# A change to a kernel

A Trainium2 kernel in Tile. Each change is traced through the code before it is run; then its result is given, and at the end why.

## The inputs

From the reference program:

~~~python
D_MODEL = 1024
BATCH = 1
SEQ = 1024
DEPTH = 1
DEC_BATCH = 8
DEC_SEQ = 8
PAST_LEN = 4096
PAGE_SIZE = 128
ATT_WIDTH = D_MODEL // 2
HEAD_DIM = 64
N_HEADS = ATT_WIDTH // HEAD_DIM
DILATED_BRANCHES = ((128, 1), (512, 4), (2048, 16))
MAX_WINDOW = max(w for w, _ in DILATED_BRANCHES)
NUM_BUCKETS = 32
MAX_DISTANCE = MAX_WINDOW
POOL_WIDTH = D_MODEL - ATT_WIDTH
POOL_WINDOWS = (2, 4, 8, 16)
N_POOL_GROUPS = len(POOL_WINDOWS)
POOL_GROUP = POOL_WIDTH // N_POOL_GROUPS
POOL_CTX = max(POOL_WINDOWS) - 1
D_FF = 4 * D_MODEL
N_ADA = 6
EPS = 1e-6
NEG_INF = -1e30
kernel_name = "hymba_dilated_pool_adaln_decoder_step"
_drawn_inputs = setup_inputs
def setup_inputs(seed: int = 0) -> dict:
    key = jax.random.key(seed)
    ks = jax.random.split(key, 20)
    nrm = jax.random.normal
    wb = min(MAX_WINDOW, PAST_LEN)
    d_in = 3 * ATT_WIDTH + POOL_WIDTH
    return {
        "x_prompt": nrm(ks[0], (BATCH, SEQ, D_MODEL), jnp.float32),
        "x_sample": nrm(ks[1], (DEC_BATCH, DEC_SEQ, D_MODEL), jnp.float32),
        "c_prompt": nrm(ks[2], (BATCH, D_MODEL), jnp.float32),
        "c_sample": nrm(ks[3], (DEC_BATCH, D_MODEL), jnp.float32),
        "cache_k": nrm(ks[4], (DEPTH, DEC_BATCH, wb, N_HEADS, HEAD_DIM), jnp.float32),
        "cache_v": nrm(ks[5], (DEPTH, DEC_BATCH, wb, N_HEADS, HEAD_DIM), jnp.float32),
        "state_pool": nrm(ks[6], (DEPTH, DEC_BATCH, POOL_CTX, POOL_WIDTH), jnp.float32),
        "w_ada": nrm(ks[7], (DEPTH, D_MODEL, N_ADA * D_MODEL), jnp.float32) * (0.5 * D_MODEL ** -0.5),
        "b_ada": 0.01 * nrm(ks[8], (DEPTH, N_ADA * D_MODEL), jnp.float32),
        "norm1_g": 1.0 + 0.05 * nrm(ks[9], (DEPTH, D_MODEL), jnp.float32),
        "norm2_g": 1.0 + 0.05 * nrm(ks[10], (DEPTH, D_MODEL), jnp.float32),
        "w_in": nrm(ks[11], (DEPTH, D_MODEL, d_in), jnp.float32) * D_MODEL ** -0.5,
        "q_norm_g": 1.0 + 0.05 * nrm(ks[12], (DEPTH, HEAD_DIM), jnp.float32),
        "k_norm_g": 1.0 + 0.05 * nrm(ks[13], (DEPTH, HEAD_DIM), jnp.float32),
        "rel_bias": 0.5 * nrm(ks[14], (NUM_BUCKETS, N_HEADS), jnp.float32),
        "w_pool": nrm(ks[15], (DEPTH, N_POOL_GROUPS, POOL_GROUP, POOL_GROUP), jnp.float32) * POOL_GROUP ** -0.5,
        "pool_scale": 1.0 + 0.1 * nrm(ks[16], (DEPTH, POOL_WIDTH), jnp.float32),
        "w_out": nrm(ks[17], (DEPTH, D_MODEL, D_MODEL), jnp.float32) * D_MODEL ** -0.5,
        "w_up": nrm(ks[18], (DEPTH, D_MODEL, D_FF), jnp.float32) * D_MODEL ** -0.5,
        "w_down": nrm(ks[19], (DEPTH, D_FF, D_MODEL), jnp.float32) * D_FF ** -0.5,
    }
def setup_inputs(seed=0):
    import zlib
    import numpy as np
    out = dict(_drawn_inputs(seed))
    spreads = {}
    factors = {'b_ada': 3.399, 'q_norm_g': 23.656, 'rel_bias': 4.047, 'pool_scale': 2.713, 'norm2_g': 2.7}
    for name, (base, spread) in spreads.items():
        noise = np.random.default_rng([zlib.crc32(name.encode()), seed]).standard_normal(out[name].shape)
        drawn = base * np.exp(spread * noise) if base else spread * noise
        out[name] = __import__('jax').numpy.asarray(drawn.astype(out[name].dtype))
    for name, factor in factors.items():
        out[name] = (out[name] * factor).astype(out[name].dtype)
    return out
~~~

## The kernel

This version passes the check below. Parts that the changes do not touch are left out, as marked.

~~~python
import itertools
import math
from contextlib import ExitStack
import numpy as np
import concourse.bass as bass
import concourse.tile as tile
from concourse import mybir
from concourse._compat import with_exitstack
F32 = mybir.dt.float32
F32R = mybir.dt.float32r
AF = mybir.ActivationFunctionType
ALU = mybir.AluOpType
PSUM = bass.MemoryType.PSUM
P = 128
D = 1024
KD = D // P
SEQ = 1024
NB = 8
TS = 8
NS = NB * TS
T = SEQ + NS
H = 8
E = 64
HP = H // 2
DFF = 4096
NFF = DFF // P
WB = 2048
NEAR = 512
NFAR = 96 * TS
NKEY = NFAR + NEAR
KCH = 5
EPS = 1e-6
BIG = -1e30
GOFF = WB + TS - 1
GLEN = 2312
FLEN = 15 * 96
GREP = 16
# ... lines 38 to 43 stand in the diff
def body(ctx: ExitStack, tc: tile.TileContext, i, o):
    nc = tc.nc
    mm = nc.tensor.matmul
    V = nc.vector
    S = nc.scalar
    G = nc.gpsimd
    def f(ap):
        return ap.bitcast(F32)
    const = ctx.enter_context(tc.tile_pool(name="const", bufs=1))
    pools = {"": tc.alloc_tile_pool(name="psum1", bufs=8, space=PSUM)}
    wpool = ctx.enter_context(tc.tile_pool(name="wpool", bufs=3))
    def ps(name, tag="ps"):
        return pools[""].tile([P, 512], F32, tag=tag, name=name, bufs=PSB[tag])
    cpk = const.tile([P, NCPK], F32, tag="cpk", name="cpk")
    nc.sync.dma_start(cpk, i["cpk"])
    def part(name):
        c0, shape = CPK[name]
        n = math.prod(shape)
        v = cpk[:, c0:c0 + n]
        if len(shape) == 2:
            v = v.rearrange("p (a b) -> p a b", b=shape[1])
        return v
    cT, bT, g1T, g2T, qkg, ident, ones, sel, selb, pscT, rcnt = (part(n) for n in CPK)
    gq = const.tile([P, 1], F32, tag="gq", name="gq")
    V.tensor_scalar_mul(gq, qkg[:, 0:1], E ** -0.5)
# ... lines 69 to 71 left out
    S.activation(cs[:, :, 0:9], cT, AF.Silu)
    warm = const.tile([P, 1], F32, tag="warm", name="warm")
    S.activation(warm, cs[:, 0, 0:1], AF.Ln, bias=1.0, scale=0.0)
    aT = const.tile([P, 48, 9], F32, tag="aT", name="aT")
    def ada_load(r, hf, k, pool, tag, bufs):
        t = pool.tile([P, 2, 512], F32, tag=tag, name=f"wa{r}_{hf}_{k}", bufs=bufs)
        src = i["w_ada"][k * P:(k + 1) * P, r * 2048:(r + 1) * 2048].rearrange("p (s c) -> p s c", s=2)
        nc.sync.dma_start(t, src[:, :, hf * 512:(hf + 1) * 512])
        return t
    def ada_mm(pa, k, t):
        for g in range(4):
            ins = mm(pa[32 * g:32 * g + 32, :256], cs[:, k, :], t[:, g // 2, (g % 2) * 256:(g % 2 + 1) * 256],
                     start=(k == 0), stop=(k == KD - 1))
        return ins
    def ada_end(r, hf, pa):
        sb = (wpool if r else nat_pool).tile([P, 256], F32, tag="tmp" if r else "nat", name=f"adas{r}_{hf}", bufs=2 if r else NNAT)
        act = S.copy(sb, pa[:, :256])
        pt = ps(f"pat{r}_{hf}")
        for j in range(2):
            nc.tensor.transpose(pt[:, j * P:(j + 1) * P], sb[:, j * P:(j + 1) * P], ident)
        for j in range(2):
            src = pt[:, j * P:(j + 1) * P].rearrange("p (s q c) -> p s q c", s=2, c=32)[:, :, :, 0:9]
            idx = aT[:, r * 16:(r + 1) * 16, :].rearrange("p (s h q j) c -> p s h q j c", s=2, h=2, q=2)
            bb = bT[:, r * 16:(r + 1) * 16].rearrange("p (s h q j) -> p s h q j", s=2, h=2, q=2)[:, :, hf, :, j]
            V.tensor_tensor(idx[:, :, hf, :, j, :], src, bb.unsqueeze(3).to_broadcast([P, 2, 2, 9]), ALU.add)
        return act
    def ada_steps():
        done = None
        for r in (1, 2):
            for hf in range(2):
                pa = ps(f"pa{r}_{hf}")
                for k in range(KD):
                    ada_mm(pa, k, ada_load(r, hf, k, wpool, "raw", NRAW))
# ... lines 105 to 109 left out
    def newton(r, v, t):
        V.scalar_tensor_tensor(t, r, -0.5, r, ALU.mult, ALU.mult)
        V.tensor_tensor(t, t, v, ALU.mult)
        V.scalar_tensor_tensor(r, t, 1.5, r, ALU.add, ALU.mult)
    def rsqrt(r, v, t):
        S.activation(t, v, AF.Ln)
        S.activation(r, t, AF.Exp, scale=-0.5)
        newton(r, v, t)
    def split_w(raw, name, eng=V):
        hi = wpool.tile([P, 1024], F32R, tag="wf", name=f"{name}h", bufs=NWF)
        lo = wpool.tile([P, 1024], F32R, tag="wf", name=f"{name}l", bufs=NWF)
        S.copy(hi, raw)
        eng.tensor_sub(lo, raw, f(hi))
        return hi, lo
    def load_w(src, name, eng=V):
        raw = wpool.tile([P, 1024], F32, tag="raw", name=f"{name}r", bufs=NRAW)
        nc.sync.dma_start(raw, src)
        return split_w(raw, name, eng)
    def bs_seq(tile3, lo, nk=4):
        return tile3[:, lo:lo + nk, 1:9].unsqueeze(3).to_broadcast([P, nk, NB, TS])
    nat_pool = tc.alloc_tile_pool(name="nat", bufs=NNAT, side="left")
    def nat(name, dt=F32):
        return nat_pool.tile([P, T], dt, tag="nat", name=name)
    side = tc.alloc_tile_pool(name="side", bufs=1, side="right")
    h1_pool = tc.alloc_tile_pool(name="h1", bufs=1, side="right")
    xts = []
    for k in range(KD):
        xt = nat(f"x{k}")
        nc.sync.dma_start(xt, i["xT"][k])
        xts.append(xt)
    gscr = tc.dram_tile([H, GREP, GLEN], F32, name="gscr")
    fscr = tc.dram_tile([H, FLEN], F32, name="fscr")
    rbias = const.tile([32, H], F32, tag="rbias", name="rbias")
    nc.sync.dma_start(rbias, i["rel_bias"])
    lm = nat_pool.tile([P, 1024], F32, tag="nat", name="lm")
    G0 = [(32 * n, c0, min(1024, GLEN + FLEN - c0)) for n, c0 in enumerate(range(0, GLEN + FLEN, 1024))]
    ohs = []
    for r0, c0, n in G0:
        oh = wpool.tile([32, 1024], F32, tag="wf", name=f"oh{c0}", bufs=NWF)
        nc.sync.dma_start(oh[:, :n], i["onehot"][:, c0:c0 + n])
        nc.sync.dma_start(lm[r0:r0 + H, :n], i["logmult"][:, c0:c0 + n])
        ohs.append(oh)
    wa0 = {(0, k): ada_load(0, 0, k, *(((wpool, "raw", NRAW), (nat_pool, "nat", NNAT))[k // 4])) for k in range(KD)}
    xs = nat_pool.tile([P, KD, NB, TS], F32, tag="nat", name="xs")
    acc = nat("acc1")
    for k in range(KD):
        if k == 0:
            S.activation(acc, xts[0], AF.Square)
        else:
            sq = wpool.tile([P, T], F32, tag="tmp", name=f"xsq{k}", bufs=2)
            act = S.activation(sq, xts[k], AF.Square)
# ... lines 161 to 172 stand in the diff
        for c in half:
            ln = S.activation(tv[:, c], vv[:, c], AF.Ln)
        with tc.issue_after(ln.ins):
            for c in half:
                S.activation(rstd[:, c], tv[:, c], AF.Exp, scale=-0.5)
        for c in half:
            newton(rstd[:, c], vv[:, c], tv[:, c])
        return ins
    fb = wpool.tile([P, 1024], F32, tag="wf", name="fb", bufs=NWF)
    pgs = []
    for d0 in (0, 512):
        pg = ps(f"pg{d0}")
        for (r0, c0, n), oh in zip(G0, ohs):
            if n > d0:
                w = min(512, n - d0)
                pe = mm(pg[r0:r0 + H, :w], rbias, oh[:, d0:d0 + w], start=True, stop=True)
                pgs.append((pg, slice(r0, r0 + H), d0, w))
    with tc.issue_after(act.ins):
        for pg, r, d0, w in pgs:
            S.copy(fb[r, d0:d0 + w], pg[r, :w])
    pa = ps("pa0_0")
    with tc.issue_after(pe.ins):
        pe = ada_mm(pa, 0, wa0[0, 0])
    with tc.issue_after(pe.ins):
        pe = rstd_of(acc, rstd1, CHUNKS, "n1")
# ... lines 198 to 200 left out
    def gemm(outs, wh, wl, xh, xl, chunks, nk, ks=None):
        for k in (range(nk) if ks is None else ks):
            kw = slice(k * P, (k + 1) * P)
            st, sp = k == 0, k == nk - 1
            for pt, (c0, n) in zip(outs, chunks):
                mm(pt[:, :n], wh[:, kw], xh(k, c0, n), start=st, stop=False)
            for pt, (c0, n) in zip(outs, chunks):
                mm(pt[:, :n], wl[:, kw], xh(k, c0, n), start=False, stop=False)
            for pt, (c0, n) in zip(outs, chunks):
                mm(pt[:, :n], wh[:, kw], xl(k, c0, n), start=False, stop=sp)
    def in_gemm(w, outs, ks):
        gemm(outs, *w, lambda k, c0, n: h1h[k][:, c0:c0 + n], lambda k, c0, n: h1l[k][:, c0:c0 + n], CHUNKS, KD, ks)
    A1 = const.tile([P, KD, 9], F32, tag="A1", name="A1")
    h1h, h1l = [], []
    for k in range(KD):
        h1h.append(h1_pool.tile([P, T], F32R, tag=f"h1h{k}", name=f"h1h{k}"))
        h1l.append(h1_pool.tile([P, T], F32R, tag=f"h1l{k}", name=f"h1l{k}"))
    def h1_half(hf):
        hk = slice(4 * hf, 4 * hf + 4)
        V.scalar_tensor_tensor(A1[:, hk], aT[:, 8 + 4 * hf:12 + 4 * hf, :], 1.0,
                               g1T[:, hk].unsqueeze(2).to_broadcast([P, 4, 9]), ALU.add, ALU.mult)
        for k in range(4 * hf, 4 * hf + 4):
            t = wpool.tile([P, T], F32, tag="tmp", name=f"hp{k}", bufs=2)
            hp = V.scalar_tensor_tensor(t[:, :SEQ], xts[k][:, :SEQ], A1[:, k, 0:1], rstd1[:, :SEQ], ALU.mult, ALU.mult)
            act = S.activation(h1h[k][:, :SEQ], t[:, :SEQ], AF.Identity, bias=aT[:, k, 0:1])
            if k == 0:
                with tc.issue_after(act.ins):
                    wi = split_w(wr[WIN0[1]], f"win{WIN0[1]}", G)
                early[WIN0[1]] = (wi, [ps(f"z{WIN0[1]}_{c}") for c in range(3)])
            if k == 4 * hf:
                rb = rstd1[:, SEQ:T].rearrange("p (b t) -> p b t", t=TS).unsqueeze(1).to_broadcast([P, 4, NB, TS])
                with tc.issue_after(hp.ins):
                    V.tensor_tensor(xs[:, hk], xs[:, hk], rb, ALU.mult)
                    V.tensor_tensor(xs[:, hk], xs[:, hk], bs_seq(A1, 4 * hf), ALU.mult)
                    V.tensor_tensor(xs[:, hk], xs[:, hk], bs_seq(aT, 4 * hf), ALU.add)
            hsf = xs[:, k].rearrange("p b t -> p (b t)")
            S.copy(h1h[k][:, SEQ:T], hsf)
            V.tensor_sub(h1l[k][:, SEQ:T], hsf, f(h1h[k][:, SEQ:T]))
            dve = V.scalar_tensor_tensor(h1l[k][:, :SEQ], t[:, :SEQ], aT[:, k, 0:1], f(h1h[k][:, :SEQ]),
                                         ALU.add, ALU.subtract)
        return dve
    wr = {}
    for n, m in enumerate(WIN0):
        wr[m] = wpool.tile([P, 1024], F32, tag="raw", name=f"win{m}r", bufs=NRAW)
        nc.sync.dma_start(wr[m], i["w_in"][m])
    for k in range(KD):
        wa0[1, k] = ada_load(0, 1, k, *((wpool, "raw", NRAW) if k % 2 else (nat_pool, "nat", NNAT)))
    act = ada_end(0, 0, pa)
    with tc.issue_after(act.ins):
        early = {m: (split_w(wr[m], f"win{m}", G), [ps(f"z{m}_{c}") for c in range(3)]) for m in WIN0[:1]}
    h1_half(0)
    pa = ps("pa0_1")
# ... lines 253 to 259 left out
    for r0, c0, n in G0:
        G.tensor_add(lm[r0:r0 + H, :n], lm[r0:r0 + H, :n], fb[r0:r0 + H, :n])
    mark = const.tile([P, 1], F32, tag="mark", name="mark")
    ins = G.tensor_copy(mark, f(h1l[KD - 1][:, 0:1]))
    with tc.issue_after(ins.ins):
        for r0, c0, n in G0:
            ng = max(0, min(n, GLEN - c0))
            if ng:
                G.dma_start(gscr[:, :, c0:c0 + ng], lm[r0:r0 + H, :ng].unsqueeze(1).to_broadcast([H, GREP, ng]))
            if ng < n:
                f0 = c0 + ng - GLEN
                G.dma_start(fscr[:, f0:f0 + n - ng], lm[r0:r0 + H, ng:n])
    later_ada = ada_steps()
    def in_tile(m):
        if m in early:
            w, outs = early[m]
            in_gemm(w, outs, range(4, KD))
        else:
            w = load_w(i["w_in"][m], f"win{m}")
            outs = [ps(f"z{m}_{c}") for c in range(3)]
            in_gemm(w, outs, range(KD))
        for _ in range(ADA_PER.get(m, 0)):
            next(later_ada, None)
        return outs
    class QK:
        def __init__(self, base, gvec, name):
            self.base, self.gvec, self.name = base, gvec, name
            self.raws, self.sqs = [], []
        def tile(self, r):
            outs = in_tile(self.base + r)
            t, sq = nat(f"{self.name}{r}"), nat(f"{self.name}sq{r}")
            for pt, (c0, n) in zip(outs, CHUNKS):
                V.tensor_copy(t[:, c0:c0 + n], pt[:, :n])
                S.activation(sq[:, c0:c0 + n], pt[:, :n], AF.Square)
            self.raws.append(t)
            self.sqs.append(sq)
        def stats(self):
            name = self.name
            rst = self.rst = nat(f"{name}rst")
            vv, tv = nat(f"{name}vv"), nat(f"{name}tv")
            for ci, (c0, n) in enumerate(CHUNKS):
                pp = ps(f"{name}ss{ci}")
                for r in range(4):
                    mm(pp[32 * r:32 * r + 32, :n], sel, self.sqs[r][:, c0:c0 + n], start=True, stop=True)
                V.tensor_scalar(vv[:, c0:c0 + n], pp[:, :n], 1.0 / E, EPS, ALU.mult, ALU.add)
            rsqrt(rst, vv, tv)
        def scale(self):
            for c0, n in CHUNKS:
                c = slice(c0, c0 + n)
                rbs = [ps(f"{self.name}rb{r}_{c0}") for r in range(4)]
                for r in range(4):
                    mm(rbs[r][:, :n], selb[32 * r:32 * r + 32, :], self.rst[32 * r:32 * r + 32, c], start=True, stop=True)
                for r in range(4):
                    V.scalar_tensor_tensor(self.raws[r][:, c], self.raws[r][:, c], self.gvec, rbs[r][:, :n], ALU.mult, ALU.mult)
    kg, qg = QK(4, gk, "k"), QK(0, gq, "q")
    kT, qT = kg.raws, qg.raws
# ... lines 316 to 319 left out
    kg.scale()
    for r in range(4):
        G.dma_start(o["kT"][r], kT[r])
# ... lines 323 to 325 left out
    bs = side.tile([P, NKEY], F32, tag="bs", name="bs")
    bnew = side.tile([P, 15 * TS], F32, tag="bnew", name="bnew")
    V.memset(bs, 0.0)
    V.memset(bnew, BIG)
    for hp in range(HP):
        r0 = 32 * hp
        g0 = 2 * hp * GREP * GLEN + TS - 1
        G.dma_start(bs[r0:r0 + 16, 0:NFAR],
                    bass.AP(tensor=fscr.tensor, offset=2 * hp * FLEN + 7 * 96,
                            ap=[[FLEN, 2], [-96, TS], [1, NFAR]]))
        G.dma_start(bs[r0:r0 + 16, NFAR:NKEY],
# ... lines 337 to 343 left out
    def pool_group(g):
# ... lines 345 to 349 left out
        while sh < w:
            nxt = wpool.tile([P, SEQ], F32, tag="tmp", name=f"pw{g}_{sh}", bufs=2)
# ... lines 352 to 369 left out
        for c, (pt, (c0, n)) in enumerate(zip(in_tile(m), CHUNKS)):
# ... lines 371 to 391 left out
        pt = ps(f"vt{r}_8")
# ... lines 393 to 411 left out
    for _ in later_ada:
# ... lines 413 to 421 left out
        kh, qh, ql = [wpool.tile([P, SEQ], F32R, tag="wf", name=f"{n}{hp}", bufs=NWF) for n in ("kh", "qh", "ql")]
# ... lines 423 to 425 left out
        for c0 in range(0, SEQ, w):
# ... lines 427 to 432 left out
    for _ in pair_prep(0, 2):
# ... lines 434 to 436 left out
    pools[""] = tc.alloc_tile_pool(name="psum2", bufs=1, space=PSUM, reuse_waits="tile")
    att = tc.alloc_tile_pool(name="att", bufs=1, side="right", reuse_waits="tile")
# ... lines 439 to 455 left out
        V.tensor_tensor_reduce(out=L[:, c0:c0 + n], in0=pt, in1=bias, scale=-1.0,
                               scalar=(3.0e38 if prev is None else prev),
                               op0=ALU.add, op1=ALU.min, accum_out=m)
        return m
    last = {}
# ... lines 461 to 472 left out
    def sample_S(b):
        st = {"m": None}
        def step(p3):
            if p3 == 0:
                st["L"] = Ls_[b] = att.tile([P, 11 * P], F32, tag="Ls", name=f"Ls{b}", bufs=2)
            L = st["L"]
            pt = ps(f"sl{b}_{p3}", "S")
            for c in range(2 * p3, min(2 * p3 + 2, KCH)):
                kch = wpool.tile([P, HP, 256], F32, tag="raw", name=f"kc{b}_{c}", bufs=NRAW)
# ... lines 482 to 500 left out
    def sample_V(b):
        st = {}
        def turn(j4):
            if j4 == 0:
                until(lambda: b in ready)
                st["po"] = ps(f"spo{b}", "po")
            L = Ls_[b]
            js = range(j4, min(j4 + 4, 11))
            for c in range(j4 // 2, min(j4 // 2 + 2, KCH)):
                st["v", c] = (wpool.tile([P, 2, 512], F32, tag="tmp", name=f"vc{b}_{c}", bufs=2) if c % 3 else
# ... lines 511 to 513 left out
            pt = ps(f"spt{b}_{j4}", "S")
            for j in js:
                nc.tensor.transpose(pt[:, (j - j4) * P:(j - j4 + 1) * P], L[:, j * P:(j + 1) * P], ident)
            PT = st["PT", j4] = att.tile([P, 512], F32, tag="PT", name=f"sPT{b}_{j4}", bufs=NPT)
            w = len(js) * P
            later(0, lambda: V.tensor_copy(PT[:, :w], pt[:, :w]))
        def product(j4):
            po, PT = st["po"], st["PT", j4]
# ... lines 522 to 526 left out
            if j4 == 8:
                st["os"] = att.tile([P, P], F32, tag="os", name=f"os{b}", bufs=2)
                later(1, lambda: (V.tensor_scalar_mul(st["os"], po[:, :P], rs_[b]), st.update(scaled=True)))
        def back():
            until(lambda: "scaled" in st)
            pt = ps(f"sot{b}", "S")
            nc.tensor.transpose(pt[:, :P], st["os"], ident)
            def copies():
                for a in range(2):
                    r0 = a * E
                    V.tensor_copy(attnS[r0:r0 + E, :, b, :],
                                  pt[r0:r0 + E, :P].rearrange("p (h c) -> p h c", c=32)[:, :, a * TS:(a + 1) * TS])
# ... lines 539 to 543 left out
    def unit_S(n, hp, g):
        kh, kl, qh, ql = stacks[hp]
        u = {}
        def step(ii, c0, n_, nk):
# ... lines 548 to 554 left out
            qc = slice(qi * P, (qi + 1) * P)
            rows = [u["L"][:, a, ii * (nk - P):ii * (nk - P) + nk] for a in range(2)]
            pts = [ps(f"S{hp}_{a}_{qi}_{c0}", "S") for a in range(2)]
            for x, (w, m) in enumerate(((qh, kh), (qh, kl), (ql, kh))):
                for a in range(2):
                    r = slice(a * E, (a + 1) * E)
                    mm(pts[a][:, :nm], w[r, qc], m[r, c0:c0 + nm], start=(x == 0), stop=(x == 2))
            b0 = (7 - qi) * P + c0
            def after():
                for a in range(2):
                    x = 2 * a + ii
                    u["m"][x] = logits(rows[a], c0, n_, pts[a][:, :n_], biases[2 * hp + a][:, b0:b0 + n_], u["m"][x],
                                       f"m{hp}_{a}_{qi}_{c0}")
                    if c0 + n_ == nk:
                        later(2, lambda a=a, x=x: u["done"].append(
                            softmax_tail(rows[a], nk, u["m"][x], u["sm"][:, x:x + 1])))
# ... lines 571 to 573 left out
        def factors():
# ... lines 575 to 577 left out
            V.tensor_tensor(u["dg"], ident.unsqueeze(1).to_broadcast([P, 4, P]),
                            rv.unsqueeze(2).to_broadcast([P, 4, P]), ALU.mult)
# ... lines 580 to 585 left out
    def unit_V(hp, g, u, done):
        st = {}
# ... lines 588 to 590 left out
        def turn(jp, a):
            if not st:
                until(lambda: len(u["done"]) == 4)
                st["po"] = ps(f"po{hp}_{g}", "po")
            pt = ps(f"pt{hp}_{a}_{g}_{jp}", "S")
# ... lines 596 to 600 left out
            PT = st[jp, a] = att.tile([P, 512], F32, tag="PT", name=f"PT{hp}_{a}_{g}_{jp}", bufs=NPT)
            later(0, lambda: S.copy(PT[:, :n * P], pt[:, :n * P]))
        def product(jp):
            po, n = st["po"], 0
            for j, iis in blocks(jp):
                w = len(iis) * P
                for a in range(2):
                    mm(po[E * a:E * a + E, iis[0] * P:2 * P], v_blk(j, (2 * hp + a) * E, E), st[jp, a][:, n:n + w],
                       start=(j == 0), stop=(j == 2 * g + 1))
                n += w
        def end():
            po = st["po"]
            until(lambda: "dg" in u)
            for a in range(2):
                mm(po[E * a:E * a + E, 2 * P:4 * P], ones[:, :E],
                   u["dg"][:, 2 * a:2 * a + 2, :].rearrange("p s c -> p (s c)"), start=True, stop=True)
            bc = att.tile([P, 2 * P], F32, tag="bc", name=f"bc{hp}_{g}", bufs=1)
            later(1, lambda: S.copy(bc, po[:, 2 * P:]))
            later(2, lambda: V.tensor_tensor(qT[hp][:, g * 2 * P:(g + 1) * 2 * P], po[:, :2 * P], bc, ALU.mult))
            if done:
                later(4, split)
        def split():
            mixh[hp], mixl[hp] = nat(f"mixh{hp}", F32R), nat(f"mixl{hp}", F32R)
            for c in (slice(0, 512), slice(512, 1024)):
                split_mix(hp, c, qT[hp][:, c], G)
# ... lines 626 to 631 left out
    def split_mix(m, c, src, eng):
        S.copy(mixh[m][:, c], src)
        eng.tensor_sub(mixl[m][:, c], src, f(mixh[m][:, c]))
    def pool_out(g):
        u = uT[g]
        mh, ml = nat(f"mixh{4 + g}", F32R), nat(f"mixl{4 + g}", F32R)
        for ci, (c0, n) in enumerate(CHUNKS):
            pt = ps(f"pp{g}_{ci}", "S")
            mm(pt[:, :n], wp[:, g, :], u[:, c0:c0 + n], start=True, stop=True)
            t = wpool.tile([P, 512], F32, tag="tmp", name=f"pe{g}_{ci}", bufs=2)
            V.tensor_scalar_mul(t[:, :n], pt[:, :n], pscT[:, g:g + 1])
            S.copy(mh[:, c0:c0 + n], t[:, :n])
# ... lines 644 to 646 left out
    vs_, ss_ = [sample_V(b) for b in range(NB)], [sample_S(b) for b in range(NB)]
    steps = ss_[0] + ss_[1]
    for b in range(NB):
        v_, s_ = vs_[b], ss_[b + 2] if b + 2 < NB else []
        for x, step in enumerate(v_):
            steps.append(step)
# ... lines 653 to 656 left out
        for _, y, x in order:
            lists[y][x]()
            tick()
    with tc.manual_schedule(engines={mybir.EngineType.PE, mybir.EngineType.DVE, mybir.EngineType.Activation}):
# ... lines 661 to 664 left out
        at = n0
# ... lines 666 to 672 left out
            for _ in range((1, 1, 2, 0)[x]):
                next(prep, None)
            sV = unit_V(hp, g, u, x == 3)
            if n + 1 < len(units):
                u, sS = unit_S(n + 1, *units[n + 1])
            else:
                sS = []
            to = n0 + round((len(steps) - n0) * sum(load[:n + 1]) / sum(load))
            weave(sV, sS, steps[at:to])
            at = to
        while due:
            tick()
    for hp in range(HP):
        sv = attnS[:, hp].rearrange("p b t -> p (b t)")
        split_mix(hp, slice(SEQ, T), sv, V)
    wp = wpool.tile([P, 4, P], F32, tag="raw", name="wp", bufs=NRAW)
    nc.sync.dma_start(wp, i["wpT"])
    with tc.issue_after(last["pool"].ins):
        for g in range(4):
            pool_out(g)
    att.release()
    side.release()
# ... lines 695 to 799 stand in the diff
            for m2 in range(2):
                m = 2 * mp + m2
                w0 = m2 * FG * P
                end = gq == NFF // FG - 1
                for part in [CHUNKS[c:c + 1] for c in range(3)] if end and m == KD - 1 else [CHUNKS]:
                    outs = [ps(f"dn{gq}_{m}_{c0}") for c0, n in part]
                    gemm(outs, wh[:, w0:w0 + FG * P], wl[:, w0:w0 + FG * P],
# ... lines 807 to 825 stand in the diff
for _n, _s in (("cT", (KD, 9)), ("bT", (48,)), ("g1T", (KD,)), ("g2T", (KD,)), ("qkg", (2,)), ("ident", (P,)),
               ("ones", (P,)), ("sel", (32,)), ("selb", (P,)), ("pscT", (4,)), ("rcnt", (4, CTX))):
# ... lines 828 to 834 stand in the diff
NWF = 6
# ... lines 836 to 842 stand in the diff
    d = np.maximum(dist, 1).astype(np.float32)
    large = 16 + (np.log(d / np.float32(16)) / np.float32(math.log(2048 / 16)) * np.float32(16)).astype(np.int32)
    bucket = np.where(dist < 16, dist, np.minimum(large, 31))
    onehot = ((bucket[None, :] == np.arange(32)[:, None]) & (dist >= 0)[None]).astype(np.float32)
    n = sum(((dist >= 0) & (dist <= w) & (dist % s == 0)).astype(np.int64) for w, s in ((128, 1), (512, 4), (2048, 16)))
    logm = np.where(n > 0, np.log(np.maximum(n, 1)), BIG).astype(np.float32)
    return onehot, np.ascontiguousarray(np.broadcast_to(logm, (H, GLEN + FLEN)))
def _tiles(w, m):
    k = w.shape[0] // P
    return w.reshape(k, P, m, P).transpose(2, 1, 0, 3).reshape(m, P, k * P)
def kernel(x_prompt, x_sample, c_prompt, c_sample, cache_k, cache_v, state_pool, w_ada, b_ada, norm1_g, norm2_g,
           w_in, q_norm_g, k_norm_g, rel_bias, w_pool, pool_scale, w_out, w_up, w_down):
    import concourse.bacc as _bacc
    from concourse.bass_utils import run_bass_kernel_spmd as _run
    x = np.concatenate([np.asarray(x_prompt).reshape(SEQ, D), np.asarray(x_sample).reshape(NS, D)], 0)
    c = np.concatenate([np.asarray(c_prompt), np.asarray(c_sample)], 0)
    rows = np.concatenate([(16 * np.arange(96)[None] + np.arange(TS)[:, None]).ravel(), np.arange(WB - NEAR, WB)])
    ck, cv = np.asarray(cache_k)[0], np.asarray(cache_v)[0]
    kc = ck[:, rows].reshape(NB, KCH, 256, HP, 2 * E).transpose(0, 1, 4, 3, 2)
    vc = cv[:, rows].reshape(NB, KCH, 2, P, H * E).transpose(0, 1, 3, 2, 4)
    onehot, logm = _distance_tables()
# ... lines 864 to 870 left out
    col = lambda a, n: np.asarray(a).reshape(n, P).T
    cpk = {
        "cT": c.T.reshape(KD, P, 9).transpose(1, 0, 2),
# ... lines 874 to 878 left out
        "ones": np.ones((P, P), np.float32),
# ... lines 880 to 884 left out
    ins = {
        "cpk": np.concatenate([np.asarray(cpk[n]).reshape(P, -1) for n in CPK], 1),
        "xT": x.T.reshape(KD, P, T),
# ... lines 888 to 895 left out
        "stT": np.pad(np.asarray(state_pool)[0].reshape(NB, CTX, 4, P).transpose(3, 2, 0, 1),
                      ((0, 0), (0, 0), (0, 0), (0, TS))),
        "w_out": _tiles(np.asarray(w_out)[0], KD),
        "w_up": _tiles(np.asarray(w_up)[0], NFF),
        "w_down": np.asarray(w_down)[0].reshape(NFF // FG, FG, P, KD // 2, 2, P).transpose(0, 3, 2, 4, 1, 5)
                    .reshape(NFF // FG, KD // 2, P, 1024),
        "cache_k": ck.reshape(NB, WB * H * E),
        "cache_v": cv.reshape(NB, WB * H * E),
    }
    nw = (WB - TS) * H * E
    outs = {"yT": (KD, P, T), "kT": (HP, P, T), "vT": (HP, P, T), "up": (4, P, CTX), "us": (P, 4, NB, CTX),
            "kw": (NB, nw), "vw": (NB, nw)}
# ... lines 908 to 913 left out
    for name, shape in outs.items():
# ... lines 915 to 918 left out
    got = {name: np.asarray(res[f"out_{name}"]) for name in outs}
    y = got["yT"].reshape(D, T).T
    k = got["kT"].reshape(H * E, T).T
    v = got["vT"].reshape(H * E, T).T
    def window(old, new):
        new = new[SEQ:].reshape(NB, TS, H, E)
        return np.ascontiguousarray(np.concatenate([old.reshape(NB, WB - TS, H, E), new], 1)[None])
    return (
        np.ascontiguousarray(y[:SEQ]).reshape(1, SEQ, D),
        np.ascontiguousarray(y[SEQ:]).reshape(NB, TS, D),
        np.ascontiguousarray(k[:SEQ]).reshape(1, 1, SEQ, H, E),
        np.ascontiguousarray(v[:SEQ]).reshape(1, 1, SEQ, H, E),
        np.ascontiguousarray(got["up"].reshape(H * E, CTX).T).reshape(1, 1, CTX, H * E),
        window(got["kw"], k),
        window(got["vw"], v),
        np.ascontiguousarray(got["us"].transpose(2, 3, 1, 0)).reshape(1, NB, CTX, 4 * P),
    )
~~~

## The check

Each version is built for the chip and then run in the instruction-level simulator with its race detector on. The run must end, and the outputs must be finite and agree with the reference within bounds. A version can fail by a data race, a semaphore race, a deadlock, NaN or inf, wrong values, a read of memory that it has not written, or a refusal by the build. The simulator fills memory that was never written with NaN and refuses most reads of bytes that still belong to an earlier tile. Tile gives a tile its slot at its first write; tiles of one tag take their slots in the order in which the code first writes them, while other ready work may be reordered; a deadlock over slots is found when the kernel is built. The race detector takes semaphore waits and drains, with what follows from them, as order. Queue order serves between TensorE's matmuls and transposes, except in the row-tile case below; on another engine it does not order a compute instruction's write after an earlier compute instruction's read, whatever the distance. It also counts as data races, when nothing orders them, two engines on one PSUM bank and 32-partition quadrant, reads included; two matmuls from different row tiles of one tiling mode into one bank and quadrant; and two Pool instructions in which different Q7 cores both read or both write the same 16 partitions, the cores being counted from each operand's start partition. A wait on an engine's compute instruction covers its earlier compute instructions. Most reads of SBUF or PSUM bytes last written under another tensor's name are refused, padding included.

## Change 1, to the kernel above

~~~diff
--- before.py
+++ after.py
@@ -38,6 +38,9 @@
 FW = 1024
 CHUNKS = ((0, 512), (512, 288), (800, 288))
 FG = 4
+T2 = T // 2
+NC = T2 // 2
+K2 = KD // 2
 POOLW = (2, 4, 8, 16)
 CTX = 15
 @with_exitstack
@@ -161,12 +164,12 @@
             V.tensor_add(acc, acc, sq)
         G.tensor_copy(xs[:, k].rearrange("p b t -> p (b t)"), xts[k][:, SEQ:T])
     rstd1 = nat("rstd1")
-    def rstd_of(acc, rstd, chunks, name):
+    def rstd_of(acc, rstd, chunks, name, tag="ps"):
         a0, a1 = chunks[0][0], chunks[-1][0] + chunks[-1][1]
         vv = wpool.tile([P, T], F32, tag="tmp", name=f"{name}v", bufs=2)
         tv = wpool.tile([P, T], F32, tag="tmp", name=f"{name}t", bufs=2)
         for ci, (c0, n) in enumerate(chunks):
-            pp = ps(f"{name}_{ci}")
+            pp = ps(f"{name}_{ci}", tag)
             ins = mm(pp[:, :n], ones, acc[:, c0:c0 + n], start=True, stop=True)
             V.tensor_scalar(vv[:, c0:c0 + n], pp[:, :n], 1.0 / D, EPS, ALU.mult, ALU.add)
         half = [slice(a0, a0 + 512), slice(a0 + 512, a1)] if a1 - a0 > 600 else [slice(a0, a1)]
@@ -695,105 +698,263 @@
     pools[""].release()
     pools[""] = tc.alloc_tile_pool(name="psum3", bufs=8, space=PSUM, reuse_waits="tile")
     xp = tc.alloc_tile_pool(name="xp", bufs=1, side="right", reuse_waits="tile")
-    X = xp.tile([P, KD, T], F32, tag="X", name="X")
-    for k in range(KD):
-        nc.sync.dma_start(X[:, k, :], i["xT"][k])
-    CA = CHUNKS[0][1]
-    NP2 = SEQ - CA
-    h2ah = xp.tile([P, KD, CA], F32R, tag="h2ah", name="h2ah")
-    h2al = xp.tile([P, KD, CA], F32R, tag="h2al", name="h2al")
+    XQ = {(a, b): xp.tile([P, K2, T2], F32, tag=f"q{a}{b}", name=f"X{a}{b}") for b in range(2) for a in range(2)}
+    def X(k, c0, n):
+        h = c0 // T2
+        return XQ[k // K2, h][:, k % K2, c0 - h * T2:c0 - h * T2 + n]
+    for b in range(2):
+        for k in range(KD):
+            nc.sync.dma_start(X(k, b * T2, T2), i["xT"][k][:, b * T2:(b + 1) * T2])
+    rstd2 = xp.tile([P, T], F32, tag="rstd2", name="rstd2")
     A2 = const.tile([P, KD, 9], F32, tag="A2", name="A2")
     V.scalar_tensor_tensor(A2, aT[:, 32:40, :], 1.0, g2T.unsqueeze(2).to_broadcast([P, KD, 9]), ALU.add, ALU.mult)
-    def add_gated(m, base, pt, c0, n):
+    xscr = tc.dram_tile([KD, P, T], F32, name="xscr")
+    uscr = tc.dram_tile([NFF, P, T], F32, name="uscr")
+    bp = tc.alloc_tile_pool(name="bp", bufs=1, side="right", reuse_waits="tile")
+    B1 = [[bp.tile([P, K2, T2], F32R, tag=f"B{k}{n}", name=f"B{k}{n}") for n in "hl"] for k in range(2)]
+    def add_gated(X, m, base, pt, c0, n):
         npr = min(n, SEQ - c0)
-        V.scalar_tensor_tensor(X[:, m, c0:c0 + npr], pt[:, :npr], aT[:, base + m, 0:1], X[:, m, c0:c0 + npr], ALU.mult, ALU.add)
+        x = X(m, c0, npr)
+        V.scalar_tensor_tensor(x, pt[:, :npr], aT[:, base + m, 0:1], x, ALU.mult, ALU.add)
         if npr < n:
             t = wpool.tile([P, NB, TS], F32, tag="gs", name=f"gs{base}_{m}_{c0}", bufs=2)
             V.tensor_tensor(t, pt[:, npr:n].rearrange("p (b t) -> p b t", t=TS),
                             aT[:, base + m, 1:9].unsqueeze(2).to_broadcast([P, NB, TS]), ALU.mult)
-            V.tensor_add(X[:, m, SEQ:T], X[:, m, SEQ:T], t.rearrange("p b t -> p (b t)"))
+            x = X(m, SEQ, NS)
+            V.tensor_add(x, x, t.rearrange("p b t -> p (b t)"))
     acc2 = nat("acc2")
-    rstd2 = xp.tile([P, T], F32, tag="rstd2", name="rstd2")
-    def out_tile(m, chunks, name, split=None):
+    def out_tile(m, chunks, name):
         a0, a1 = chunks[0][0], chunks[-1][0] + chunks[-1][1]
         wh, wl = load_w(i["w_out"][m], f"wo{name}{m}")
         outs = [ps(f"o{name}{m}_{c}") for c in range(len(chunks))]
         gemm(outs, wh, wl, lambda k, c0, n: mixh[k][:, c0:c0 + n], lambda k, c0, n: mixl[k][:, c0:c0 + n], chunks, KD)
         for pt, (c0, n) in zip(outs, chunks):
-            add_gated(m, 16, pt, c0, n)
+            add_gated(X, m, 16, pt, c0, n)
         if m == 0:
-            S.activation(acc2[:, a0:a1], X[:, m, a0:a1], AF.Square)
+            S.activation(acc2[:, a0:a1], X(m, a0, a1 - a0), AF.Square)
         else:
             sq = wpool.tile([P, T], F32, tag="tmp", name=f"sq{name}{m}", bufs=2)
-            S.activation(sq[:, a0:a1], X[:, m, a0:a1], AF.Square)
+            S.activation(sq[:, a0:a1], X(m, a0, a1 - a0), AF.Square)
             V.tensor_add(acc2[:, a0:a1], acc2[:, a0:a1], sq[:, a0:a1])
-    def h2_prompt(k, hh, hl, c0, n):
-        t = wpool.tile([P, T], F32, tag="tmp", name=f"h2p{k}_{c0}", bufs=2)
-        V.scalar_tensor_tensor(t[:, :n], X[:, k, c0:c0 + n], A2[:, k, 0:1], rstd2[:, c0:c0 + n], ALU.mult, ALU.mult)
-        S.activation(hh[:, k, :n], t[:, :n], AF.Identity, bias=aT[:, 24 + k, 0:1])
-        V.scalar_tensor_tensor(hl[:, k, :n], t[:, :n], aT[:, 24 + k, 0:1], f(hh[:, k, :n]), ALU.add, ALU.subtract)
+        G.dma_start(xscr[m][:, a0:a1], X(m, a0, a1 - a0))
+    def split(hi, lo, src):
+        S.copy(hi, src)
+        V.tensor_sub(lo, src, f(hi))
+    def h2_rows(k, half):
+        c0 = half * T2
+        n = min(T2, SEQ - c0)
+        x = X(k, c0, n)
+        V.scalar_tensor_tensor(x, x, A2[:, k, 0:1], rstd2[:, c0:c0 + n], ALU.mult, ALU.mult)
+        S.activation(x, x, AF.Identity, bias=aT[:, 24 + k, 0:1])
     def windows(b, src):
         ins = G.tensor_copy(mark, src)
         with tc.issue_after(ins.ins):
             G.dma_start(o["kw"][b], i["cache_k"][b, TS * H * E:])
             G.dma_start(o["vw"][b], i["cache_v"][b, TS * H * E:])
+    HALF = [((c, NC), (c + NC, NC)) for c in (0, T2)]
     for m in range(KD):
-        out_tile(m, CHUNKS[:1], "a")
-    out_tile(0, CHUNKS[1:], "b")
-    rstd_of(acc2, rstd2, CHUNKS[:1], "n2a")
+        out_tile(m, HALF[0], "a")
+    out_tile(0, HALF[1], "b")
+    rstd_of(acc2, rstd2, HALF[0], "n2a")
     for m in range(1, KD):
-        out_tile(m, CHUNKS[1:], "b")
+        out_tile(m, HALF[1], "b")
         if m == 1:
             windows(0, rstd2[:, 0:1])
             for k in range(KD):
-                h2_prompt(k, h2ah, h2al, 0, CA)
-    ups = {}
-    h2b = []
-    def h2_of(j):
-        return lambda k, c0, n: (h2ah, h2al)[j][:, k, c0:c0 + n] if c0 < CA else h2b[j][:, k, c0 - CA:c0 - CA + n]
-    def up_gemm(ff, c):
-        gemm(ups[ff][1][c:], *ups[ff][0], h2_of(0), h2_of(1), CHUNKS[:1] if c == 0 else CHUNKS[1:], KD)
-    def up_a(ff):
-        ups[ff] = load_w(i["w_up"][ff], f"wu{ff}"), [ps(f"up{ff}_0")]
-        up_gemm(ff, 0)
-    up_a(0)
-    rstd_of(acc2, rstd2, CHUNKS[1:], "n2b")
-    up_a(1)
-    up_a(2)
+                h2_rows(k, 0)
+                split(B1[k // K2][0][:, k % K2], B1[k // K2][1][:, k % K2], X(k, 0, T2))
+    pools[""].release()
+    pools[""] = tc.alloc_tile_pool(name="psum4", bufs=1, space=PSUM, reuse_waits="tile")
+    raws, wts = {}, {}
+    def up_raw(m):
+        raws[m] = []
+        for x in range(2):
+            raw = wpool.tile([P, 1024], F32, tag="raw", name=f"wu{m}_{x}r", bufs=NRAW)
+            nc.sync.dma_start(raw, i["w_up"][m + x * NFF // 2])
+            raws[m].append(raw)
+    def up_w(m, g):
+        top, bot = raws[m]
+        a11, a12, a21, a22 = top[:, :512], top[:, 512:], bot[:, :512], bot[:, 512:]
+        if g == 0:
+            src, n = top, 1024
+        elif g == 3:
+            src, n = a22, 512
+        elif g == 1:
+            src, n = wpool.tile([P, T], F32, tag="tmp", name=f"ws{m}", bufs=2)[:, :1024], 1024
+            V.tensor_add(src[:, :512], a21, a22)
+            V.tensor_sub(src[:, 512:], src[:, :512], a11)
+            s2[m] = src[:, 512:]
+        else:
+            src, n = top, 1024
+            V.tensor_sub(a11, a11, a21)
+            V.tensor_sub(a12, a12, s2[m])
+        hi = wpool.tile([P, 1024], F32R, tag="wf", name=f"wu{m}_{g}h", bufs=NWF)
+        lo = wpool.tile([P, 1024], F32R, tag="wf", name=f"wu{m}_{g}l", bufs=NWF)
+        S.copy(hi[:, :n], src)
+        V.tensor_sub(lo[:, :n], src, f(hi[:, :n]))
+        wts[m, g] = hi, lo
+    s2, ops = {}, {1: (0, 0), 2: (0, 512), 5: (1, 0), 6: (1, 512), 7: (2, 0), 3: (2, 512), 4: (3, 0)}
+    bs2 = {1: B1[0], 2: B1[1]}
+    banks, held = {}, {}
+    def bank(m, x):
+        if (m, x) not in banks:
+            banks[m, x] = [ps(f"u{x}{m}_{c}", "px" if x == "X" else "pyz") for c in range(2)]
+        return banks[m, x]
+    def hold(m, n, src):
+        held[m, n] = []
+        for c in range(2):
+            t = fr.tile([P, NC], F32, tag=f"held{n}{c}", name=f"h{n}_{m}_{c}", bufs=1 if n == 1 else 2)
+            S.copy(t, src[c][:, :NC])
+            held[m, n].append(t)
+    def result(m, x, half, src, with_):
+        r = fr.tile([P, T2], F32, tag="rt", name=f"r{m}_{x}{half}", bufs=NRT)
+        for c in range(2):
+            dst = r[:, c * NC:(c + 1) * NC]
+            if with_ is None:
+                S.copy(dst, src[c][:, :NC])
+            else:
+                V.tensor_add(dst, src[c][:, :NC], held[m, with_][c])
+        V.scalar_tensor_tensor(r, r, 0.0, r, ALU.max, ALU.mult)
+        G.dma_start(uscr[m + x * NFF // 2][:, half * T2:(half + 1) * T2], r)
+    START = {1: "X", 5: "Y", 2: "Z"}
+    HOME = {1: "X", 6: "X", 7: "X", 4: "X", 5: "Y", 3: "Y", 2: "Z"}
+    def prod(m, n):
+        x = HOME[n]
+        g, w0 = ops[n]
+        hi, lo = wts[m, g]
+        bh, bl = bs2[n]
+        outs = bank(m, x)
+        for k in range(K2):
+            kw = slice(w0 + k * P, w0 + (k + 1) * P)
+            for w, b in ((hi, bh), (lo, bh), (hi, bl)):
+                for c in range(2):
+                    mm(outs[c][:, :NC], w[:, kw], b[:, k, c * NC:(c + 1) * NC], start=(START.get(n) == x and k == 0 and w is hi and b is bh),
+                       stop=(k == K2 - 1 and b is bl), skip_group_check=(n in (6, 7, 3, 4)))
+        if n == 1:
+            hold(m, 1, outs)
+        elif n == 5:
+            hold(m, 5, outs)
+        elif n == 6:
+            hold(m, 6, outs)
+        elif n == 2:
+            result(m, 0, 0, outs, 1)
+        elif n == 7:
+            result(m, 1, 1, outs, 5)
+        elif n == 3:
+            result(m, 0, 1, outs, 6)
+        else:
+            result(m, 1, 0, outs, None)
+    for m in range(2):
+        up_raw(m)
+        up_w(m, 0)
+    up_w(0, 1)
     nat_pool.release()
     fr = tc.alloc_tile_pool(name="fr", bufs=1, side="left", reuse_waits="tile")
-    NBC = T - CA
-    h2bh = fr.tile([P, KD, NBC], F32R, tag="h2bh", name="h2bh")
-    h2bl = fr.tile([P, KD, NBC], F32R, tag="h2bl", name="h2bl")
-    h2b += [h2bh, h2bl]
-    hs2 = wpool.tile([P, KD, NB, TS], F32, tag="tmp", name="hs2", bufs=2)
-    V.tensor_tensor(hs2, X[:, :, SEQ:T].rearrange("p k (b t) -> p k b t", t=TS),
-                    rstd2[:, SEQ:T].rearrange("p (b t) -> p b t", t=TS).unsqueeze(1).to_broadcast([P, KD, NB, TS]), ALU.mult)
-    V.tensor_tensor(hs2, hs2, bs_seq(A2, 0, KD), ALU.mult)
-    V.tensor_tensor(hs2, hs2, bs_seq(aT, 24, KD), ALU.add)
-    hs2f = hs2.rearrange("p k b t -> p k (b t)")
-    S.copy(h2bh[:, :, NP2:NBC], hs2f)
-    V.tensor_sub(h2bl[:, :, NP2:NBC], hs2f, f(h2bh[:, :, NP2:NBC]))
+    T1h, T1l, T2h, T2l, T3h, T3l, T4l = [fr.tile([P, K2, T2], F32R, tag=n, name=n) for n in
+                                         ("T1h", "T1l", "T2h", "T2l", "T3h", "T3l", "T4l")]
+    bs2.update({5: (T1h, T1l), 6: (T2h, T2l), 7: (T3h, T3l)})
+    xsq = [XQ[a, 1][:, :, SEQ - T2:].rearrange("p k (b t) -> p k b t", t=TS) for a in range(2)]
+    hi_of = lambda hi, src: lambda j: S.copy(hi[:, j], src(j))
+    lo_of = lambda hi, lo, src: lambda j: V.tensor_sub(lo[:, j], src(j), f(hi[:, j]))
+    B = lambda k, half: X(k, half * T2, T2)
+    def lagged(*stages):
+        for t in range(K2 + max(lag for lag, _ in stages)):
+            for lag, st in stages:
+                if 0 <= t - lag < K2:
+                    st(t - lag)
+    with tc.manual_schedule(engines={mybir.EngineType.PE, mybir.EngineType.DVE, mybir.EngineType.Activation}):
+        prod(0, 1)
+        vt = wpool.tile([P, T], F32, tag="tmp", name="n2bv", bufs=2)
+        vv, tv = vt[:, :T2], vt[:, T2:]
+        for c0, n in HALF[1]:
+            pp = ps(f"n2b_{c0}", "pyz")
+            mm(pp[:, :n], ones, acc2[:, c0:c0 + n], start=True, stop=True)
+            V.tensor_scalar(vv[:, c0 - T2:c0 - T2 + n], pp[:, :n], 1.0 / D, EPS, ALU.mult, ALU.add)
+        S.activation(tv, vv, AF.Ln)
+        S.activation(rstd2[:, T2:], tv, AF.Exp, scale=-0.5)
+        newton(rstd2[:, T2:], vv, tv)
+        prod(0, 2)
+        rsb = rstd2[:, SEQ:T].rearrange("p (b t) -> p b t", t=TS).unsqueeze(1).to_broadcast([P, K2, NB, TS])
+        def samples(a):
+            V.tensor_tensor(xsq[a], xsq[a], rsb, ALU.mult)
+            V.tensor_tensor(xsq[a], xsq[a], bs_seq(A2, K2 * a), ALU.mult)
+            V.tensor_tensor(xsq[a], xsq[a], bs_seq(aT, 24 + K2 * a), ALU.add)
+        samples(0)
+        lagged((0, lambda j: h2_rows(j, 1)),
+               (1, lambda j: V.tensor_sub(B(j, 0), B(j, 1), B(j, 0))),
+               (1, hi_of(T1h, lambda j: B(j, 0))),
+               (2, lo_of(T1h, T1l, lambda j: B(j, 0))))
+        prod(1, 1)
+        up_w(0, 2)
+        prod(1, 2)
+        up_w(1, 1)
+        prod(0, 5)
+        samples(1)
+        lagged((0, lambda j: h2_rows(K2 + j, 1)),
+               (1, lambda j: V.tensor_sub(B(j, 0), B(K2 + j, 1), B(j, 0))),
+               (1, hi_of(T2h, lambda j: B(j, 0))),
+               (2, lambda j: V.tensor_sub(B(K2 + j, 0), B(K2 + j, 0), B(j, 0))),
+               (2, lo_of(T2h, T2l, lambda j: B(j, 0))))
+        prod(1, 5)
+        prod(0, 6)
+        lagged((0, lambda j: V.tensor_sub(B(j, 1), B(K2 + j, 1), B(j, 1))),
+               (0, hi_of(T3h, lambda j: B(j, 1))),
+               (1, lo_of(T3h, T3l, lambda j: B(j, 1))))
+        prod(1, 6)
+        prod(0, 7)
+        up_w(1, 2)
+        B4h, B4l = [xp.tile([P, K2, T2], F32R, tag=t, name=n) for t, n in (("q00", "B4h"), ("q01", "B4l"))]
+        bs2[3] = B4h, B4l
+        lagged((0, hi_of(B4h, lambda j: B(K2 + j, 1))), (0, lo_of(B4h, B4l, lambda j: B(K2 + j, 1))))
+        prod(1, 7)
+        prod(0, 3)
+        up_w(0, 3)
+        T4h = xp.tile([P, K2, T2], F32R, tag="q11", name="T4h")
+        bs2[4] = T4h, T4l
+        lagged((0, hi_of(T4h, lambda j: B(K2 + j, 0))), (0, lo_of(T4h, T4l, lambda j: B(K2 + j, 0))))
+        prod(1, 3)
+        prod(0, 4)
+        up_w(1, 3)
+    up_raw(2)
+    up_w(2, 0)
+    prod(1, 4)
+    up_w(2, 1)
+    NM = NFF // 2
+    for m in range(2, NM):
+        last = m == NM - 1
+        if not last:
+            up_raw(m + 1)
+        for n in (1, 5, 6, 2, 7, 3, 4) if not last else (1, 2, 5, 6, 7, 3, 4):
+            prod(m, n)
+            if n == 1 and m in (3, 6, 9, 12):
+                windows(m // 3, held[m, 1][0][:, 0:1])
+            if n == 5:
+                up_w(m, 2)
+            elif n == 2 and not last or last and n == 6:
+                up_w(m, 3)
+            elif n == 7 and not last:
+                up_w(m + 1, 0)
+            elif n == 3 and not last:
+                up_w(m + 1, 1)
+    bp.release()
+    fa = tc.alloc_tile_pool(name="fa", bufs=1, side="right", reuse_waits="tile")
+    fs_ = {}
+    def load_f(ff, pool):
+        raw = fb.tile([P, T], F32, tag="fraw", name=f"f{ff}r", bufs=FG)
+        nc.sync.dma_start(raw, uscr[ff])
+        fh = pool.tile([P, T], F32R, tag="fh", name=f"fh{ff}", bufs=FG)
+        fl = pool.tile([P, T], F32R, tag="fl", name=f"fl{ff}", bufs=FG)
+        split(fh, fl, raw)
+        fs_[ff] = (fh, fl)
+    fr.release()
+    pools[""].release()
+    pools[""] = tc.alloc_tile_pool(name="psum5", bufs=8, space=PSUM, reuse_waits="tile")
+    fb = tc.alloc_tile_pool(name="fb", bufs=1, side="left", reuse_waits="tile")
+    for ff in range(FG):
+        load_f(ff, fa)
+    X3 = fb.tile([P, KD, T], F32, tag="X3", name="X3")
     for k in range(KD):
-        h2_prompt(k, h2bh, h2bl, CA, NP2)
-    fs_ = {}
-    def up(ff):
-        if ff in ups:
-            outs = ups[ff][1]
-            outs += [ps(f"up{ff}_{c}") for c in (1, 2)]
-            up_gemm(ff, 1)
-        else:
-            outs = [ps(f"up{ff}_{c}") for c in range(3)]
-            gemm(outs, *load_w(i["w_up"][ff], f"wu{ff}"), h2_of(0), h2_of(1), CHUNKS, KD)
-        r = wpool.tile([P, T], F32, tag="tmp", name=f"r{ff}", bufs=2)
-        for pt, (c0, n) in zip(outs, CHUNKS):
-            S.activation(r[:, c0:c0 + n], pt[:, :n], AF.Relu)
-        V.tensor_tensor(r, r, r, ALU.mult)
-        fh = fr.tile([P, T], F32R, tag="fh", name=f"fh{ff}", bufs=NFR)
-        fl = fr.tile([P, T], F32R, tag="fl", name=f"fl{ff}", bufs=NFR)
-        S.copy(fh, r)
-        V.tensor_sub(fl, r, f(fh))
-        fs_[ff] = (fh, fl)
+        nc.sync.dma_start(X3[:, k, :], xscr[k])
     def down(gq):
         for mp in range(KD // 2):
             wh, wl = load_w(i["w_down"][gq, mp], f"wd{gq}_{mp}")
@@ -807,19 +968,19 @@
                          lambda k, c0, n: fs_[gq * FG + k][0][:, c0:c0 + n],
                          lambda k, c0, n: fs_[gq * FG + k][1][:, c0:c0 + n], part, FG)
                     for pt, (c0, n) in zip(outs, part):
-                        add_gated(m, 40, pt, c0, n)
+                        add_gated(lambda m, c0, n: X3[:, m, c0:c0 + n], m, 40, pt, c0, n)
                     if end:
                         c0, c1 = part[0][0], part[-1][0] + part[-1][1]
-                        nc.sync.dma_start(o["yT"][m][:, c0:c1], X[:, m, c0:c1])
-    nxt = 0
+                        nc.sync.dma_start(o["yT"][m][:, c0:c1], X3[:, m, c0:c1])
+            if mp == 0 and gq + 1 < NFF // FG:
+                for ff in range((gq + 1) * FG, (gq + 2) * FG):
+                    load_f(ff, fa if gq % 2 else fb)
     for gq in range(NFF // FG):
-        while nxt < min(NFF, (gq + 1) * FG + 1):
-            up(nxt)
-            nxt += 1
-        if gq + 1 < NB:
-            windows(gq + 1, f(fs_[gq * FG][0][:, 0:1]))
         down(gq)
-    fr.release()
+        if gq in (0, 2, 4):
+            windows(5 + gq // 2, f(fs_[(gq + 2) * FG - 1][0][:, 0:1]))
+    fb.release()
+    fa.release()
     xp.release()
     pools[""].release()
 CPK, NCPK = {}, 0
@@ -828,7 +989,7 @@
     CPK[_n] = (NCPK, _s)
     NCPK += math.prod(_s)
 ADA_PER = {m: 2 if m in (4, 5, 6, 7) else 3 for m in (4, 5, 6, 7, 0, 1, 2, 3, 12, 13, 14, 15)}
-PSB = {"ps": 8, "S": 5, "po": 3}
+PSB = {"ps": 8, "px": 4, "pyz": 4, "S": 5, "po": 3}
 NRAW = 4
 WIN0 = (4, 5)
 NVC = 1
@@ -836,7 +997,7 @@
 NNAT = 17
 NFS = 4
 NPT = 5
-NFR = 5
+NRT = 4
 def _distance_tables():
     far = WB + 7 - np.arange(15)[:, None] - 16 * np.arange(96)[None]
     dist = np.concatenate([GOFF - np.arange(GLEN), far.ravel()])
~~~

### Trace

1. The hunks, in diff order.
 - Constants: T2 = 544, NC = 272, K2 = 4.
 - `rstd_of` gains a PSUM tag.
 - X becomes four tiles `q00..q11` in `xp`. `xscr` and `uscr` are added in DRAM, and pool `bp` holds `B1`.
 - The out projection runs in two halves of 544 columns.
 - The up projection becomes seven half-size products, with PSUM tags `px` and `pyz`, and `T1h..T4l`, `held*` and `rt` in `fr`.
 - Results go to `uscr`. The down projection reads them back through `fa` and `fb`, with `X3` in `fb`.
 - `PSB` gains two tags, and `NRT = 4` replaces `NFR`.

2. Out projection. `HALF` gives (0,272),(272,272) and (544,272),(816,272). Does any chunk cross a quarter tile? `X(k, c0, n)` uses `h = c0 // T2`, and 272+272 = 544 ends exactly at the edge. The samples start at 1024, so h = 1 with local columns 480..543. For the last chunk npr = 208, and `X(m, SEQ, NS)` stays inside the tile. Each `G.dma_start(xscr[m][:, a0:a1], ...)` follows the add in program order, and the later in-place `h2_rows` is a tracked write after a read. `xscr` is filled for all m and both halves before `X3` loads it. This closes.

3. Algebra. `up_w` g=1 makes S1 = a21+a22 and S2 = S1−a11. g=2 makes S3 = a11−a21 and S4 = a12−S2, in place. The activations give T1 = b12−b11, T2 = b22−T1 and T3 = b22−b12, and the last is stored as b21−T2.
 - X accumulates P1, P6, P7 and P4. With T4 negated, its end value P1+P6+P7−S is C21.
 - After P7, X plus held P5 is C22.
 - Y = P5+P3 plus held 6 (P1+P6) is C12.
 - Z plus held 1 is C11.
 
 The calls `result(m,1,1,..,5)`, `result(m,0,1,..,6)`, `result(m,0,0,..,1)` and `result(m,1,0,..)` match these. The square of relu is `max(r,0)*r`. The values are right.

4. PSUM. `start` is true only for n = 1, 5, 2 at k = 0 with the first operand pair, so it occurs once per bank tile. Each `ps` tile is a whole bank, so the Trainium skill's rule that `first_mm` clears a whole bank's bits harms no other group. The later products find bits set and add. Reading X mid-group is allowed on the hardware by the same skill page when synchronised, each product here ends with `stop` true before X is read, and Tile orders a read and a write of one tile.
 - `pyz` in the prologue: two `n2b` tiles, Z0 (two), Z1 (takes the `n2b` slots), Y0 (takes Z0), Y1 (takes Z1). Each predecessor's last reader is written earlier.
 - `px`: X0 and X1 fill four; X2 starts in the loop after `prod(0, 4)`.
 
 No cycle appears.

5. Weight rings. `wf` has 6 slots, three pairs. Pairs in order: (0,0),(1,0),(0,1), then (0,2) over (0,0) after `prod(0, 2)`, (1,1) over (1,0) after `prod(1, 2)`, (1,2) over (0,1) after `prod(0, 6)`, (0,3) over (1,0)'s successor or (0,2)? (0,3) takes (1,0)'s successor (1,1), last used by `prod(1, 6)`, which precedes it. (1,3) takes (0,2), last used by `prod(0, 3)`. (2,0) takes (1,2) after `prod(1, 3)`.
 
 A middle trip: (m,3) takes (m,1) after n=6, (m+1,0) takes (m,0) after n=2, and (m+1,1) takes (m,2) after n=3. At m=15 the order 1,2,5,6 puts (15,3) after n=6, when (15,0) is done. `raw` holds two m at 4 slots: `up_raw(2)` comes after both `up_w(m,3)` of its predecessors, except none is still unread. In `tmp`, `ws0` is free before `ws1` needs a slot, since `s2[0]` was read by `up_w(0, 2)` earlier. This closes.

6. Reused quarters. `B4h` and `B4l` take q00 and q01. q00 holds T1, read last by `lo_of(T1h, ...)`; q01 holds T3, read last by `lo_of(T3h, ...)`. Both precede. `T4h` takes q11 after B4 has read it. All are fully written before the products. This closes.

7. Space in the up phase, in bytes per partition.
 - `xp` 4·8704 + 4352 = 39168; `bp` 34816.
 - `fr`: 7·8704 = 60928, held 2176 + 4352 + 4352 = 10880, rt 4·2176 = 8704; total 80512.
 - `wpool`: raw 16384, wf 24576, tmp 8704, gs 512; total 50176.
 
 The sum is 204672 without `const`. `cpk` has 618 columns (72+48+8+8+2+128+128+32+128+4+60) = 2472, `aT` is 1728, and A1 and A2 are 576 together: 4776 printed. The total is 209448. The Trainium skill gives 224 KiB less 16 KiB of DMA scratch, about 208 KiB = 212992. This fits, with about 3.5 KB left for the unprinted `cs` and small tiles.

8. Space in the down phase. `bp.release()` frees 34816 and `fa` takes fh 4·4352 + fl 4·4352 = 34816 in its place, so the right side stays at 73984 because `xp.release()` comes only at the end. On the left, `fr` (80512) goes and `fb` comes: `fraw` with `bufs=FG` is 4·4352 = 17408, fh and fl are 34816, and `X3` [P, 8, 1088] is 34816. That is 87040, which is 6528 more than `fr`.
 
 Sum: 39168 + 34816 + 87040 + 50176 = 211200. Only 1792 remain for `const`, while `cpk` alone needs 2472. With the printed 4776 the total is 215976, over 212992 by 2984.

9. Can the overflow be avoided? `xp`'s quarters are dead here but the pool is still open. The `wpool` tags raw, tmp and gs are still used by `load_w` and `add_gated` or sized by earlier uses, and the pool lives in `ctx`. `fb`'s tags are all written: groups 1, 3, 5 and 7 use `fb`, groups 0, 2, 4 and 6 use `fa`. For comparison, the old phase needed 71936 + 80384 + 50176 + 4776 = 207272, which fits. The unprinted tiles can only add to `const` or `wpool` in this phase.

10. Remaining places. `load_f` reads `fb` after the name is rebound to the pool, since the first call follows the `fb = tc.alloc_tile_pool` line. `windows` covers 0, then 1..4 at m = 3, 6, 9, 12, then 5, 6, 7 at gq = 0, 2, 4; each probe tile is loaded by then, as `down(gq)` loads group gq+1. `uscr` rows are written in both halves before each load, and Tile tracks that tile.

11. Weighing. Arithmetic, PSUM groups and rings hold. The one fault found is the SBUF total in the down phase, about 3 KB or more above 208 KiB, certain on every schedule if the limit is that figure. The forecast is that the build finds no space for `fb`. The residual doubt is the exact usable size.

Verdict before the run: the build refuses it (chance of passing: 29 in 100).

### Result

The version passed the check. It also gave the right result on a Trainium2 chip.

## Why change 1 passed

A near version deadlocked:

~~~text
DeadlockException: Deadlock detected!
Tile wu2_0r_6742 (needed by I-6743, InstDMACopy from kernel.py::768) is waiting for a slot of tag 'raw' of pool 'wpool' (bufs=4); all of that tag's slots are held by wu0_0r_6219, wu0_1r_6221, wu1_0r_6227, wu1_1r_6229.
Tile n2bt_6285 (needed by I-6292, InstActivation from kernel.py::877) is waiting for a slot of tag 'tmp' of pool 'wpool' (bufs=2); all of that tag's slots are held by n2bv_6284, ws0_6235.
If the tiles on a line above must be live at the same time, raise bufs= for their tag or give some of them another tag.
  line 1073, in kernel: with tile.TileContext(nc, schedule_with_timeline_sim=True) as tc:
~~~

From that version to this one (the hunks that bear on the fault; 11 others are left out):

~~~diff
--- before.py
+++ after.py
@@ -868,19 +865,20 @@
     with tc.manual_schedule(engines={mybir.EngineType.PE, mybir.EngineType.DVE, mybir.EngineType.Activation}):
         prod(0, 1)
-        vv = wpool.tile([P, T], F32, tag="tmp", name="n2bv", bufs=2)
-        tv = wpool.tile([P, T], F32, tag="tmp", name="n2bt", bufs=2)
+        vt = wpool.tile([P, T], F32, tag="tmp", name="n2bv", bufs=2)
+        vv, tv = vt[:, :T2], vt[:, T2:]
         for c0, n in HALF[1]:
             pp = ps(f"n2b_{c0}", "pyz")
             mm(pp[:, :n], ones, acc2[:, c0:c0 + n], start=True, stop=True)
-            V.tensor_scalar(vv[:, c0:c0 + n], pp[:, :n], 1.0 / D, EPS, ALU.mult, ALU.add)
-        c = slice(T2, T)
-        S.activation(tv[:, c], vv[:, c], AF.Ln)
-        S.activation(rstd2[:, c], tv[:, c], AF.Exp, scale=-0.5)
-        newton(rstd2[:, c], vv[:, c], tv[:, c])
+            V.tensor_scalar(vv[:, c0 - T2:c0 - T2 + n], pp[:, :n], 1.0 / D, EPS, ALU.mult, ALU.add)
+        S.activation(tv, vv, AF.Ln)
+        S.activation(rstd2[:, T2:], tv, AF.Exp, scale=-0.5)
+        newton(rstd2[:, T2:], vv, tv)
         prod(0, 2)
-        rsb = rstd2[:, SEQ:T].rearrange("p (b t) -> p b t", t=TS).unsqueeze(1).to_broadcast([P, KD, NB, TS])
-        V.tensor_tensor(xs2, xs2, rsb, ALU.mult)
-        V.tensor_tensor(xs2, xs2, bs_seq(A2, 0, KD), ALU.mult)
-        V.tensor_tensor(xs2, xs2, bs_seq(aT, 24, KD), ALU.add)
+        rsb = rstd2[:, SEQ:T].rearrange("p (b t) -> p b t", t=TS).unsqueeze(1).to_broadcast([P, K2, NB, TS])
+        def samples(a):
+            V.tensor_tensor(xsq[a], xsq[a], rsb, ALU.mult)
+            V.tensor_tensor(xsq[a], xsq[a], bs_seq(A2, K2 * a), ALU.mult)
+            V.tensor_tensor(xsq[a], xsq[a], bs_seq(aT, 24 + K2 * a), ALU.add)
+        samples(0)
         lagged((0, lambda j: h2_rows(j, 1)),
                (1, lambda j: V.tensor_sub(B(j, 0), B(j, 1), B(j, 0))),
@@ -888,7 +886,9 @@
                (2, lo_of(T1h, T1l, lambda j: B(j, 0))))
         prod(1, 1)
+        up_w(0, 2)
+        prod(1, 2)
         up_w(1, 1)
-        prod(1, 2)
         prod(0, 5)
+        samples(1)
         lagged((0, lambda j: h2_rows(K2 + j, 1)),
                (1, lambda j: V.tensor_sub(B(j, 0), B(K2 + j, 1), B(j, 0))),
@@ -898,5 +898,4 @@
         prod(1, 5)
         prod(0, 6)
-        up_w(0, 2)
         lagged((0, lambda j: V.tensor_sub(B(j, 1), B(K2 + j, 1), B(j, 1))),
                (0, hi_of(T3h, lambda j: B(j, 1))),
~~~

The deciding place is tag `tmp` of `wpool`, with two slots, at the start of the manual schedule. `up_w(0, 1)` writes `ws0`, and `s2[m] = src[:, 512:]` keeps it live until `up_w(0, 2)` runs `V.tensor_sub(a12, a12, s2[m])`. One slot is therefore left for the second norm.

The passing version uses a single tile: `vt = wpool.tile([P, T], ...)` and `vv, tv = vt[:, :T2], vt[:, T2:]`. Two halves of 544 columns fill its 1088, so the norm needs no second slot.

The near version made `n2bv` and `n2bt` separate tiles. Its message says `n2bt` waits with `n2bv_6284` and `ws0_6235` holding both slots. `n2bv` is still needed by `newton`, and `ws0` is freed only by `up_w(0, 2)`, which the fixed order put after `prod(0, 6)`. That is a cycle. The `raw` line is likely a consequence: `wu2_0r` waits for raws that the stalled `up_w` calls still have to read.

Moving `up_w(0, 2)` ahead of `up_w(1, 1)` also frees `ws0` before `ws1` needs a slot. That move alone would leave `n2bt` stuck, since it still follows the norm; this is not run. The rule, from the code and the message: a live tile keeps its slot, and manual order cannot move its last reader forward. On the chip the version gave the right result.

The trace in hindsight. Step 8 went wrong, with steps 9 and 11 built on it. The sum 215976 recounts correctly from the shapes that it counts (it leaves out `cs`, `vs`, `rbias` and the one-column tiles), but step 8 took step 7's "about 208 KiB = 212992" as the limit that the build enforces. The Trainium skill gives 224 KiB active and only an approximate 208 KiB after scratch; 215976 is 13400 below 229376. The run shows that the phase fits; it does not show the exact limit. Step 11 says "certain on every schedule if the limit is that figure"; that condition did not hold for this kernel, and the forecast of a refusal rested on it.

Step 5 checked `tmp` only for `ws0` and `ws1` and skipped `n2bv`, the place where the near version failed. Counting live `tmp` tiles at `vt` would have shown two for two slots.

Step 6 is also false on q00: the second `lagged` call overwrites T1 with T2 there, and the last reader is `lo_of(T2h, ...)`. The conclusion holds, because that reader still precedes `B4h`. Step 3's "P1+P6+P7−S" is wrong as written: `bs2[4]` holds b21−T2, so X ends as P1+P6+P7+P4 with that operand, which is C21, and the conclusion stands. Step 5's remark on `up_raw(2)`, "except none is still unread", is garbled; the raws of m = 0 are all read by `up_w(0, 3)`, written before it.

To carry over. When a manually ordered block keeps a scratch tile live across other work, count the live tiles of its tag at each new first write, and where they already fill the tag's slots, check that a holder's last reader comes before it in that order. The skill page's 208 KiB takes off 16 KiB of DMA scratch; it does not settle an overflow of a few KiB until the kernel's own scratch size (`dynamic_dma_scratch_size`) is checked.
